# A change to a kernel

A Trainium2 kernel in Tile. Each change is traced through the code before it is run; then its result is given, and at the end why.

## The inputs

From the reference program:

~~~python
D_MODEL = 2048
BATCH = 1
SEQ = 256
DEPTH = 2
GRID_W = 64
CTX_LEN = 256
ROPE_THETA = 10000.0
NORM_EPS = 1e-6
Q_BLOCK = 128
A_HEADS = 4
A_KV_HEADS = 2
A_HEAD_DIM = 128
A_WIDTH = A_HEADS * A_HEAD_DIM
A_KV_WIDTH = A_KV_HEADS * A_HEAD_DIM
LRU_WIDTH = 512
LRU_BLOCKS = 4
LRU_CONV = 4
LRU_C = 8.0
DN_HEADS = 4
DN_HEAD_DIM = 128
DN_WIDTH = DN_HEADS * DN_HEAD_DIM
DN_CONV = 4
DN_CHUNK = 64
MLA_HEADS = 4
MLA_Q_RANK = 384
MLA_KV_RANK = 256
MLA_NOPE = 128
MLA_ROPE = 64
MLA_V = 128
MLA_WIDTH = MLA_HEADS * MLA_V
MIX_WIDTH = A_WIDTH + LRU_WIDTH + DN_WIDTH + MLA_WIDTH
IN_SPLITS = (
    A_WIDTH, A_KV_WIDTH, A_KV_WIDTH, A_WIDTH,
    LRU_WIDTH, LRU_WIDTH,
    3 * DN_WIDTH, DN_WIDTH, 4 * DN_HEADS,
    MLA_Q_RANK, MLA_KV_RANK, MLA_ROPE, MLA_WIDTH,
)
IN_WIDTH = sum(IN_SPLITS)
kernel_name = 'hybrid_parallel_heads_dit_block'
~~~

The reference program's inputs, by name, type and shape:

~~~text
x: float32 [1, 256, 2048]
c: float32 [1, 2048]
ctx: float32 [1, 256, 2048]
c_ctx: float32 [2048]
norm_w: float32 [2, 2048]
w_ada: float32 [2, 2048, 6144]
b_ada: float32 [2, 6144]
w_in: float32 [2, 2048, 5840]
w_out: float32 [2, 2048, 2048]
attn_q_norm: float32 [2, 128]
attn_k_norm: float32 [2, 128]
lru_conv_w: float32 [2, 4, 512]
lru_conv_b: float32 [2, 512]
lru_w_a: float32 [2, 2, 4, 128, 128]
lru_b_a: float32 [2, 2, 512]
lru_w_x: float32 [2, 2, 4, 128, 128]
lru_b_x: float32 [2, 2, 512]
lru_lambda: float32 [2, 2, 512]
dn_conv_w: float32 [2, 4, 1536]
dn_a_log: float32 [2, 2, 4]
dn_dt_bias: float32 [2, 2, 4]
dn_norm_w: float32 [2, 128]
mla_q_norm: float32 [2, 384]
mla_kv_norm: float32 [2, 256]
mla_w_uq: float32 [2, 384, 768]
mla_w_ukv: float32 [2, 256, 1024]
mla_q_qk_norm: float32 [2, 192]
mla_k_qk_norm: float32 [2, 192]
~~~

## The kernel

This version passes the check below. Parts that the changes do not touch are left out, as marked.

~~~python
from contextlib import ExitStack
import numpy as np
import concourse.bass as bass
import concourse.tile as tile
from concourse import mybir
from concourse._compat import with_exitstack
F32 = mybir.dt.float32
F32R = mybir.dt.float32r
BF16 = mybir.dt.bfloat16
AF = mybir.ActivationFunctionType
ALU = mybir.AluOpType
AX = mybir.AxisListType
PSUM = bass.MemoryType.PSUM
LAYERS = 2
DM = 2048
KT = 16
T = 512
TC = 256
EPS = 1e-6
TILES = (
    [f"cq{h}" for h in range(4)] + [f"ck{h}" for h in range(4)] + [f"cv{h}" for h in range(4)]
    + [f"zc{h}" for h in range(4)] + [f"zd{h}" for h in range(4)] + [f"za{h}" for h in range(4)]
# ... lines 23 to 26 left out
TIDX = {n: i for i, n in enumerate(TILES)}
# ... lines 28 to 30 left out
PRM = {}
_n = 0
for _name, _w in (("b_ada", 48), ("norm_w", 16), ("qn_a", 1), ("kn_a", 1), ("lru_cw", 16), ("lru_cb", 4),
                  ("lru_ba", 8), ("lru_bx", 8), ("lru_lam", 8), ("dn_cw", 48), ("dn_nw", 1), ("mq", 3),
                  ("mkv", 2), ("mqn", 1), ("mqr", 1), ("mkn", 1), ("mkr", 1)):
    PRM[_name] = (_n, _n + _w)
    _n += _w
NPRM = _n
CST = {}
_n = 0
for _name, _w in (("ident", 128), ("triF", 128), ("triB", 128), ("sL", 128), ("sU", 128), ("ones", 32),
                  ("permA", 128), ("permD", 128), ("halves", 32)):
    CST[_name] = (_n, _n + _w)
    _n += _w
NCST = _n
def constants():
    f = np.float32
    c = np.zeros((128, NCST), f)
    def put(name, a):
        s, e = CST[name]
        c[: a.shape[0], s:e] = a.reshape(a.shape[0], -1)
# ... lines 52 to 59 left out
    for s in (32, 64):
        same = (i // s) == (j // s)
        ms.append((same & np.where((i // s) % 2 == 0, j <= i, j >= i)).astype(f))
        mo.append(((i // (2 * s) == j // (2 * s)) & ~same).astype(f))
    put("ones", np.ones((128, 32), f))
    def partner(d, half):
        blk = d // (2 * half)
        r = d % (2 * half)
        return blk * 2 * half + (r + half) % (2 * half)
# ... lines 69 to 84 left out
    rows, cols = (t // 64).astype(f), (t % 64).astype(f)
    def tables(dim, reps):
# ... lines 87 to 97 left out
        return np.tile(cs, (reps, 1)), np.tile(sn, (reps, 1))
    rope = np.stack([np.concatenate(tables(128, 1), 1), np.concatenate(tables(64, 2), 1)])
    return c, np.concatenate(ms + mo, 1), s4, rope
class Flow:
    def __init__(self):
        self.clock, self.count = 0.0, 0
        self.tasks, self.done = [], set()
    def spawn(self, gen, delay=0.0):
        self.count += 1
        self.tasks.append([self.clock + delay, self.count, gen, None])
    def mark(self, event):
        self.done.add(event)
    def ready(self):
        for t in self.tasks:
            if t[3] is not None and t[3] in self.done:
                t[0], t[3] = self.clock, None
        return sorted((t for t in self.tasks if t[3] is None), key=lambda t: t[:2])
    def advance(self, t):
        try:
            y = next(t[2])
        except StopIteration:
            self.tasks.remove(t)
            return
        if isinstance(y, str):
            t[3] = y
        else:
            t[0] = self.clock + y
    def run(self, main):
        wait, live = None, True
        while live or self.tasks:
            q = self.ready()
            if q and q[0][0] <= self.clock:
                self.advance(q[0])
                continue
            if wait in self.done:
                wait = None
            if live and wait is None:
                try:
                    wait = next(main)
                except StopIteration:
                    live = False
                continue
            assert q, (wait, [t[3] for t in self.tasks])
            self.clock = q[0][0]
class Block:
    def __init__(self, ctx, tc, io):
        self.tc, self.nc, self.io = tc, tc.nc, io
        self.flow = Flow()
        self.last_pe = self.last_load = self.last_pool = None
        self.sb = ctx.enter_context(tc.tile_pool(name="sb", bufs=1))
        self.ps = ctx.enter_context(tc.tile_pool(name="ps", bufs=1, space=PSUM))
        self.setup()
    BUFS = {
# ... lines 151 to 153 left out
    PBUFS = {"gm": 2, "px": 6}
    def st(self, shape, tag, dtype=F32, name=None):
        return self.sb.tile(shape, dtype, tag=tag, name=name or tag, bufs=self.BUFS.get(tag, 1))
    def pt(self, shape, tag="px"):
        return self.ps.tile(shape, F32, tag=tag, name=tag, bufs=self.PBUFS[tag])
    def one(self, shape, name, dtype=F32):
        return self.sb.tile(shape, dtype, tag=name, name=name, bufs=1)
    def in_order(self, ins, us):
        self.flow.clock += us
        if self.last_pe is not None:
            self.behind(ins.ins, self.last_pe, "TensorE order")
        self.last_pe = ins.ins.name
    def mm(self, out, lhsT, rhs, start=True, stop=True, us=None):
        n = 1
        for s in rhs.shape[1:]:
            n *= s
        passes = 1 if rhs.dtype == F32R else 4
        self.in_order(self.nc.tensor.matmul(out, lhsT=lhsT, rhs=rhs, start=start, stop=stop),
                      us or max(n, 128) * passes / 2400.0)
    def tr(self, out, in_, b=0):
        n = in_.shape[0]
        self.in_order(self.nc.tensor.transpose(out, in_, self.c["ident"][b:b + n, b:b + n]), 0.107)
    def act(self, out, in_, func=AF.Identity, scale=1.0, bias=0.0, **kw):
        if func == AF.Identity and isinstance(bias, float) and bias == 0.0 and isinstance(scale, float):
            func = AF.Copy
        self.nc.scalar.activation(out=out, in_=in_, func=func, scale=scale, bias=bias, **kw)
    def tt(self, out, a, b, op, eng=None):
        i = (eng or self.nc.vector).tensor_tensor(out=out, in0=a, in1=b, op=op)
        if eng is self.nc.gpsimd:
            self.pool(i)
    def stt(self, out, in0, scalar, in1, op0, op1):
        self.nc.vector.scalar_tensor_tensor(out=out, in0=in0, scalar=scalar, in1=in1, op0=op0, op1=op1)
    def ts(self, out, in0, s1, s2, op0, op1=None, eng=None):
        if op1 is None:
            i = (eng or self.nc.vector).tensor_scalar(out=out, in0=in0, scalar1=s1, scalar2=None, op0=op0)
        else:
            i = (eng or self.nc.vector).tensor_scalar(out=out, in0=in0, scalar1=s1, scalar2=s2, op0=op0, op1=op1)
        if eng is self.nc.gpsimd:
            self.pool(i)
    def load(self, out, in_):
        i = self.nc.sync.dma_start(out=out, in_=in_).ins
        if self.last_load is not None:
            self.behind(i, self.last_load, "load order")
        self.last_load = i.name
    def behind(self, i, name, why):
        self.tc.add_manual_dep(i, name, mybir.DependencyInfo(
            mybir.DependencyClass.NoSync, mybir.DependencyReason.DATA), reason=why)
    def pool(self, ins):
        if self.last_pool is not None:
            self.behind(ins.ins, self.last_pool, "Pool order")
        self.last_pool = ins.ins.name
    def hp(self):
        return self.tc.high_priority()
    def rsqrt(self, t, n):
        self.pool(self.nc.gpsimd.tensor_tensor(out=t, in0=t, in1=self.mhalf[:, :n], op=ALU.pow))
    def setup(self):
        nc, io = self.nc, self.io
# ... lines 211 to 220 left out
        self.prm = []
# ... lines 222 to 230 left out
        self.act(th, cc, AF.Tanh, scale=0.5)
        self.stt(th, th, 1.0, cc, ALU.add, ALU.mult)
        sil = self.one([128, 32], "csil")
        self.ts(sil, th, 0.5, None, ALU.mult)
        self.csil = sil.rearrange("p (v k) -> p v k", v=2)
        self.arow = self.one([128, 128], "arow")
        nc.vector.memset(self.arow, 0.0)
        self.mod = [self.one([128, 48, 2], f"mod{l}") for l in range(LAYERS)]
        self.modA = [self.one([128, 16, 2], f"modA{l}") for l in range(LAYERS)]
        self.sp = []
    def softplus(self, x, n, w):
        a, b, z, q = (w[:, i * n:i * n + n] for i in range(4))
        self.act(a, x, AF.Abs)
        self.act(a, a, AF.Exp, scale=-1.0)
        self.ts(b, a, 2.0, None, ALU.add)
        self.nc.vector.reciprocal(out=b, in_=b)
# ... lines 247 to 249 left out
        for k in range(17, 1, -2):
            self.stt(q, q, 1.0 / k, b, ALU.add, ALU.mult)
        self.stt(q, q, 1.0, z, ALU.add, ALU.mult)
        self.ts(a, x, 0.0, None, ALU.max)
        self.stt(q, q, 2.0, a, ALU.mult, ALU.add)
        return q
    def split(self, raw, hi, lo, eng=None):
        self.act(hi, raw)
        self.tt(lo, raw, hi.bitcast(F32), ALU.subtract, eng)
    def unit_list(self):
        io, out = self.io, []
        for l in range(LAYERS):
            for u in range(4):
                out += [io["w_in"][l, TIDX[name], u] for name in self.FIRST]
            for name in self.ORDER:
                out += [io["w_in"][l, TIDX[name], u] for u in range(4)]
            out += [io["w_out"][l, f, u] for f in range(KT) for u in range(4)]
        return iter(out)
    def weights(self):
        while len(self.ahead) < 3:
            src = next(self.units, None)
            if src is None:
                break
            with self.hp():
                raw = self.st([128, 512], "raw")
                self.load(raw, src)
                hi = self.st([128, 512], "hi", F32R)
                lo = self.st([128, 512], "lo", F32R)
                self.nunit += 1
                self.split(raw, hi, lo, self.nc.gpsimd if self.nunit % self.POOL == 0 else None)
            self.ahead.append((hi, lo))
        return self.ahead.pop(0)
    def mac(self, ps, hi, lo, kk, c):
        a, b = self.hs[kk]
        w = slice((kk % 4) * 128, (kk % 4) * 128 + 128)
        self.mm(ps[:, c], hi[:, w], a[:, c], start=(kk == 0), stop=False)
        self.mm(ps[:, c], hi[:, w], b[:, c], start=False, stop=False)
        self.mm(ps[:, c], lo[:, w], a[:, c], start=False, stop=(kk == KT - 1))
    def gemm(self, t0):
        ps = self.pt([128, T], "gm")
        for u in range(4):
            hi, lo = self.weights()
            for kk in range(4 * u, 4 * u + 4):
                self.mac(ps, hi, lo, kk, slice(t0, T))
                yield
        return ps
    def gemm_multi(self, names):
        pss = [self.pt([128, T]) for g in names]
        for u in range(4):
            yield f"h{u}"
            for name, ps in zip(names, pss):
                hi, lo = self.weights()
                for kk in range(4 * u, 4 * u + 4):
                    self.mac(ps, hi, lo, kk, slice(0, T))
                    yield
            self.flow.mark(f"m{u}")
        return pss
    def ada_pe(self, l, ch):
        ps = self.pt([128, 128], "gm")
        for k in range(KT):
            with self.hp():
                raw = self.st([128, 512], "r2" if k % 2 else "c2", name="araw")
                self.load(raw, self.io["w_ada"][l, ch, k])
            for j in range(4):
                self.mm(ps[32 * j:32 * j + 2, :], self.csil[:, :, k], raw[:, 128 * j:128 * j + 128],
                        start=(k == 0), stop=(k == KT - 1), us=0.07)
            yield 0.45
        for j in range(4):
            self.act(self.arow[32 * j:32 * j + 2, :], ps[32 * j:32 * j + 2, :])
        yield 1.5
        pb = self.pt([128, 128], "gm")
        self.tr(pb, self.arow)
        self.ada_fin(l, ch * 4, pb.rearrange("p (j r) -> p j r", j=4)[:, :, 0:2])
    def ada_fin(self, l, c0, pb):
        n, w = pb.shape[1:]
        bias = self.prm[l][0]["b_ada"][:, c0:c0 + n].unsqueeze(2).to_broadcast([128, n, w])
        self.tt(self.mod[l][:, c0:c0 + n, 0:w], pb, bias, ALU.add)
    def mod_a(self, l, j):
        s = slice(4 * j, 4 * j + 4)
        nw = self.prm[l][0]["norm_w"][:, s].unsqueeze(2).to_broadcast([128, 4, 2])
        self.ts(self.modA[l][:, s, :], self.mod[l][:, 16 + 4 * j:20 + 4 * j, :], 1.0, None, ALU.add)
        self.tt(self.modA[l][:, s, :], self.modA[l][:, s, :], nw, ALU.mult)
    def ada_bg(self, items):
        for n, (l, ch, w) in enumerate(items):
            nv = 2 if l == 0 or ch < 8 else 1
            c0 = ch * 4 + 2 * w
            pe = n % 4 in self.on_pe
            acc = [] if pe else [self.st([128, 256], "aacc") for _ in range(nv)]
            for k in range(KT):
                raw = self.st([128, 256], "araw")
                i = self.nc.sync.dma_start(out=raw, in_=self.io["w_ada"][l, ch, k, :, w * 256:w * 256 + 256])
                if k == 0:
                    self.behind(i.ins, self.last_load, "load order")
                acc.append(raw)
                if pe:
                    if k % 2:
                        yield 3.0
                        if k == 1:
                            ps = self.pt([128, 128])
                        for j in range(4):
                            self.mm(ps[32 * j:32 * j + 2, :], self.csil[:, :, k - 1 + j // 2],
                                    acc[k - 1 + j // 2][:, 128 * (j % 2):128 * (j % 2) + 128],
                                    start=(k == 1), stop=(k == KT - 1), us=0.07)
                    continue
                with self.tc.high_priority(-100):
                    for v in range(nv):
                        s = self.csil[:, v, k:k + 1]
                        if k == 0:
                            self.ts(acc[v], raw, s, None, ALU.mult)
                        else:
                            self.stt(acc[v], raw, s, acc[v], ALU.mult, ALU.add)
                if k % 2:
                    yield self.pace
            if pe:
                for j in range(4):
                    self.act(self.arow[32 * j:32 * j + 2, :], ps[32 * j:32 * j + 2, :])
                yield 1.5
                pb = self.pt([128, 128])
                self.tr(pb, self.arow)
                pb = pb.rearrange("p (k i r) -> p k i r", k=2, i=2)
                self.ada_fin(l, c0, pb[:, 0, :, 0:nv])
                m = self.mod[l][:, c0:c0 + 2, 0:nv]
                self.tt(m, pb[:, 1, :, 0:nv], m, ALU.add)
            else:
                yield 4.0
                pb = yield from self.colsum([a[:, 128 * i:128 * i + 128] for a in acc[:nv] for i in range(2)])
                self.ada_fin(l, c0, pb.rearrange("p (v i) r -> p i v r", i=2)[:, 0:2, 0:nv, 0])
            self.flow.mark(f"ada{l}.{ch}.{w}")
    on_pe = ()
    def colsum(self, parts, lhsT=None, j0=0):
        p = self.pt([128, 128])
        for j, x in enumerate(parts, j0):
            k = x.shape[0]
            self.mm(p[32 * j:32 * j + 32, :], (self.c["ones"] if lhsT is None else lhsT)[0:k, :], x, us=0.07)
        return (yield from self.turn(p, j0, len(parts)))
    def turn(self, p, j0, n):
        r = slice(32 * j0, 32 * (j0 + n))
        row = self.st([128, 128], "sr", name="sr")
        self.act(row[r, :], p[r, :])
        yield 1.0
        q = self.pt([128, 128])
        self.tr(q[:, r], row[r, :], 32 * j0)
        return q.rearrange("p (j r) -> p j r", j=4)
    def ssq(self, sq, tiles=range(4), kp=slice(0, 128), lhsT=None):
        return (yield from self.colsum([sq[kp, self.tok(t)] for t in tiles], lhsT, tiles[0]))
    def rows(self, r, n):
        R = self.st([128, 4, 2 * n], "sm", F32R, name="R")
        self.nc.vector.tensor_copy(out=R[:, :, 0:n], in_=r)
        self.tt(R[:, :, n:2 * n], r, R[:, :, 0:n].bitcast(F32), ALU.subtract)
        yield 1.0
        p = self.pt([128, T])
        for t in range(4):
            self.tr(p[0:2 * n, t * 128:t * 128 + 128], R[:, t, :].bitcast(F32))
        RT = self.st([4, T], "sq", F32R, name="RT")
        self.act(RT[0:2 * n, :], p[0:2 * n, :])
        yield 1.5
        return RT
    def bc(self, RT, n, i):
        p = self.pt([128, T])
        self.mm(p, self.sel[0:2 * n, i, :], RT[0:2 * n, :])
        return p
    def sq_add(self, k, x, us=0.7):
        if k == 0:
            self.sqsum = self.pt([128, 128])
        t = self.st([128, T], "t2", name="sqx")
        self.act(t, x, AF.Square)
        yield us
        for j in range(4):
            self.mm(self.sqsum[32 * j:32 * j + 32, :], self.c["ones"], t[:, self.tok(j)], start=(k == 0),
                    stop=(k == KT - 1), us=0.07)
    def rstd(self):
        pb = yield from self.turn(self.sqsum, 0, 4)
        r = self.st([128, 4, 1], "sm", name="rx")
        self.ts(r, pb[:, :, 0:1], 1.0 / DM, EPS, ALU.mult, ALU.add)
        self.rsqrt(r.rearrange("p a b -> p (a b)"), 4)
        yield 2.0
        RT = yield from self.rows(r.to_broadcast([128, 4, 2]), 2)
        p = self.bc(RT, 2, 0)
        self.rbc = self.st([128, T], "oo", name="rbc")
        self.act(self.rbc, p)
    def make_h(self, l, k):
        hi = self.st([128, T], "h", F32R, name="hhi")
        lo = self.st([128, T], "h", F32R, name="hlo")
        u = self.xk[k]
        for half, v in ((0, 1), (1, 0)):
            c = slice(half * TC, half * TC + TC)
            a, b = self.modA[l][:, k, v:v + 1], self.mod[l][:, k, v:v + 1]
            if k % 2:
                self.ts(u[:, c], u[:, c], a, b, ALU.mult, ALU.add)
            else:
                self.act(u[:, c], u[:, c], AF.Identity, scale=a, bias=b)
        self.split(u, hi, lo)
        self.hs.append((hi, lo))
    def start0(self):
        self.xk = []
        for k in range(KT):
            with self.hp():
                x = self.st([128, T], "q2" if k < 12 else "y", name="xk")
                self.load(x, self.io["xT"][k])
            self.xk.append(x)
        self.flow.spawn(self.norm0())
        for u in range(4):
            for ch in (u, 4 + u):
                yield from self.ada_pe(0, ch)
            self.flow.spawn(self.quarter0(u))
    def norm0(self):
        for k in range(KT):
            yield from self.sq_add(k, self.xk[k])
        yield from self.rstd()
        for k in range(KT):
            self.tt(self.xk[k], self.xk[k], self.rbc, ALU.mult, self.nc.gpsimd if k % 2 else None)
        self.flow.mark("x")
    def quarter0(self, u):
        self.mod_a(0, u)
        yield "x"
        for k in range(4 * u, 4 * u + 4):
            self.make_h(0, k)
        yield 10.0
        self.flow.mark(f"h{u}")
    def start1(self):
        yield 2.0
        yield from self.rstd()
        self.xk = []
        for u in range(4):
            for k in range(4 * u, 4 * u + 4):
                x = self.st([128, T], "y", name="xk")
                self.nc.sync.dma_start(out=x, in_=self.xsrc[k])
                self.xk.append(x)
                self.tt(x, x, self.rbc, ALU.mult)
                self.make_h(1, k)
            self.flow.mark(f"h{u}")
    def conv(self, ps, w, bias, t0, tag="t2"):
        n = (T - t0) // TC
        acc = self.st([128, T], tag, name="cacc")
        self.act(acc[:, t0:], ps[:, t0:], AF.Identity, scale=w[2], bias=bias)
        a = acc[:, t0:].rearrange("p (b t) -> p b t", b=n)
        p = ps[:, t0:].rearrange("p (b t) -> p b t", b=n)
        for j, d, s in ((0, slice(2, 256), slice(0, 254)), (1, slice(1, 256), slice(0, 255)),
                        (3, slice(0, 255), slice(1, 256))):
            self.stt(a[:, :, d], p[:, :, s], w[j], a[:, :, d], ALU.mult, ALU.add)
        return acc
    def gate(self, ps):
        t0 = self.t0
        th = self.st([128, T], "t2", name="zt")
        self.act(th[:, t0:], ps[:, t0:], AF.Tanh, scale=0.5)
        return th
    def z_tile(self, g, h, ps):
        t0 = self.t0
        y = self.st([128, T], "y", name=f"y{g}{h}")
        th = self.gate(ps)
        self.stt(y[:, t0:], th[:, t0:], 1.0, ps[:, t0:], ALU.add, ALU.mult)
        self.y[g, h] = y
        self.flow.mark(f"z{g}{h}")
        return
        yield
    def zb_tile(self, n, ps):
        t0 = self.t0
        th = self.gate(ps)
        self.stt(th[:, t0:], th[:, t0:], 1.0, ps[:, t0:], ALU.add, ALU.mult)
        y = self.y["b", n]
        self.stt(y[:, t0:], th[:, t0:], 0.5, y[:, t0:], ALU.mult, ALU.mult)
        return
        yield
    def y_mul(self, g, h, o, c):
        y = self.y[g, h]
        self.stt(y[:, c], o, 0.5, y[:, c], ALU.mult, ALU.mult)
    def y_spill(self, g, h):
        i = 4 * "cda".index(g) + h
        self.nc.sync.dma_start(out=self.yd[i][:, self.t0:], in_=self.y[g, h][:, self.t0:])
    def c_gates(self, u):
        nc = self.nc
        pb = self.pt([128, 4, 128])
# ... lines 522 to 524 left out
        row = self.prm[self.l][1]
        def sm(name):
            return self.one([128, 4, 2, 4], "g_" + name)
        w = self.st([128, TC], "ct", name="gw")
# ... lines 529 to 555 left out
        G, EG, ED, EL, NB = sm("G"), sm("EG"), sm("ED"), sm("EL"), sm("NB")
# ... lines 557 to 564 left out
        DB = self.one([128, 4, 4], "g_DB")
# ... lines 566 to 569 left out
        self.act(u, ps, AF.Identity, scale=self.prm[self.l][0]["mkr"])
        sq = self.st([128, T], "sq", name="sq")
# ... lines 572 to 586 left out
        pb = yield from self.ssq(sq, kp=slice(0, 64))
# ... lines 588 to 595 left out
        acc = self.conv(ps, [cw[:, 4 * i + j:4 * i + j + 1] for j in range(4)], 0.0, t0)
# ... lines 597 to 601 left out
        sq = self.st([128, T], "sq", name="csq")
# ... lines 603 to 605 left out
    def c_keys(self, pss):
# ... lines 607 to 614 left out
        for p in range(2):
            r = rk[:, 2 * p:2 * p + 2, :]
            yield 2.5
            RT = yield from self.rows(r.rearrange("p h t -> p t h"), 2)
# ... lines 619 to 628 left out
    def cq_tile(self, h, ps):
        tl = slice(self.qt[0], 4)
        q = self.cq[h] = self.st([128, T], "q2", name=f"cq{h}")
        pb = yield from self.c_tile("q", h, ps, q)
        self.ts(self.vq[:, tl, h:h + 1], pb[:, tl, 0:1], 128 * EPS, 512 * EPS * EPS, ALU.mult, ALU.add)
        self.flow.mark(f"cq{h}")
    def cv_tile(self, h, ps):
        v = self.cv[h] = self.st([128, T], "q2", name=f"cv{h}")
        yield from self.c_tile("v", h, ps, v)
        if h == 3:
            yield 4.0
        self.flow.mark(f"cv{h}")
    def tok(self, t):
        return slice(t * 128, t * 128 + 128)
    def b4(self, m):
        return m.unsqueeze(1).to_broadcast([128, 4, 128])
    def c_lower(self):
        nc, gg = self.nc, self.gg
        C = self.st([128, 2, 4, 4, 32], "p4", name="C")
        self.E, self.LLT = [], []
        for t in range(4):
            tok = self.tok(t)
            GT = self.st([128, 2, 4, 128], "p4", name="GT")
# ... lines 652 to 654 left out
            B = self.st([128, 4, 128], "e", name="B")
# ... lines 656 to 663 left out
            E = self.st([128, 4, 128], "c2", name="E")
# ... lines 665 to 674 left out
            LLT = self.st([128, 4, 128], "r2", name="LLT")
# ... lines 676 to 687 left out
    def c_sub(self):
        nc = self.nc
        L = self.st([128, 32, 32], "p4", name="Ls")
        X = self.st([128, 32, 32], "p4", name="Xs")
        self.pool(nc.gpsimd.dma_start(out=L, in_=self.ls.rearrange("s (b r) c -> (s b) r c", b=4)))
        eng = nc.gpsimd
# ... lines 694 to 711 left out
    def c_at(self, t):
        pq = self.pt([128, 4, 128])
        pe = self.pt([128, 4, 128])
        tok = self.tok(t)
        for h in range(4):
            self.mm(pq[:, h, :], self.ck[h][:, tok], self.cq[h][:, tok])
        for h in range(4):
            self.tr(pe[:, h, :], self.E[t][:, h, :])
        A = self.E[t]
        self.act(A, pe)
        self.tt(A, A, pq, ALU.mult)
    def c_level(self, t):
        nc = self.nc
        b4 = self.b4
        FG = self.st([128, 8, 128], "p4", name="FG")
# ... lines 727 to 732 left out
        FF = self.st([128, 8, 128], "p4", name="FF")
# ... lines 734 to 738 left out
        F, FT = FF[:, 0:4, :], FF[:, 4:8, :]
        LLT = self.LLT[t]
        for lev in range(2):
# ... lines 742 to 744 left out
            Z, YT = FG[:, 0:4, :], FG[:, 4:8, :]
# ... lines 746 to 748 left out
            P = self.st([128, 4, 128], "r2", name="P")
# ... lines 750 to 761 left out
            else:
                for h in range(4):
                    self.mm(py[:, h, :], P[:, h, :], YT[:, h, :])
                X = self.st([128, 4, 128], "c2", name="XT")
                self.tt(X, FT, py, ALU.add)
        self.XT.append(X)
    def c_bk(self, t):
        gg = self.gg
        tok = self.tok(t)
        out = [self.st([128, 8, 128], "p4", name="bk") for _ in range(2)]
        for c, g, s in ((self.cv, "bh", slice(0, 4)), (self.ck, "ED", slice(4, 8))):
            p = self.pt([128, 4, 128])
            for h in range(4):
                self.tr(p[:, h, :], c[h][:, tok])
            for d in range(2):
                self.tt(out[d][:, s, :], p, gg[g][:, t, d, :].unsqueeze(2).to_broadcast([128, 4, 128]), ALU.mult)
        self.bk[t] = out
# ... lines 779 to 797 left out
    def c_lane(self, d):
        s = None
        for si, t in enumerate(((0, 1, 2, 3), (1, 0, 3, 2))[d]):
            if si == 2:
                self.flow.mark(f"half{d}")
                yield "lat"
            s = yield from self.c_step(d, t, si, s)
# ... lines 805 to 808 left out
        tok = self.tok(t)
# ... lines 810 to 867 left out
        sq = self.st([128, 128], "rt", name="osq")
# ... lines 869 to 879 left out
        self.act(o, po, AF.Identity, scale=self.prm[self.l][0]["dn_nw"])
# ... lines 881 to 888 left out
        n, S = len(chains), {}
# ... lines 890 to 903 left out
    def a_score(self, c):
        nk, rs = c["nk"], c["rs"]()
        S = self.pt([128, T])
# ... lines 907 to 912 left out
        P = self.st([128, T], "e", name="P")
        self.act(P[:, :nk], S[:, :nk], AF.Exp, scale=rs, bias=m[:, 1:2], accum_out=m[:, 2:3])
        self.nc.vector.reciprocal(out=m[:, 3:4], in_=m[:, 2:3])
        self.ts(P[:, :nk], P[:, :nk], m[:, 3:4], None, ALU.mult)
        return P
    def a_turn(self, c, P):
        nt = c["nk"] // 128
        pt = self.pt([128, 4, 128])
        for i in range(nt):
            self.tr(pt[:, i, :], P[:, i * 128:i * 128 + 128])
        PT = self.st([128, 4, 128], "r2", name="PT")
        self.act(PT[:, :nt, :], pt[:, :nt, :])
        return PT
    def a_out(self, c, PT):
        nt = c["nk"] // 128
        po = self.pt([128, 128])
        for i in range(nt):
            self.mm(po, c["v"](i), PT[:, i, :], start=(i == 0), stop=(i == nt - 1))
        g, h, t = c["to"]
        self.y_mul(g, h, po, self.tok(t))
        if t == 3:
            self.y_spill(g, h)
            self.flow.mark(f"{g}{h}")
    def rope_tab(self, i):
        t = self.st([128, 2, TC], "oo", name="rope")
        self.nc.sync.dma_start(out=t, in_=self.io["rope"][i].rearrange("p (a t) -> p a t", a=2))
        return t
    def rope(self, x, perm, tab):
        lat = x[:, TC:T]
        pp = self.pt([128, TC])
        self.mm(pp, self.c[perm], lat)
        t = self.st([128, TC], "rt")
        self.tt(t, pp, tab[:, 1, :], ALU.mult)
        self.tt(lat, lat, tab[:, 0, :], ALU.mult)
        self.tt(lat, lat, t, ALU.add)
    def ak_tile(self, g, ps):
        prm = self.prm[self.l][0]
# ... lines 950 to 957 left out
        self.act(k, ps, AF.Identity, scale=prm["kn_a"])
        sq = self.st([128, T], "sq", name="sq")
# ... lines 960 to 962 left out
        pb = yield from self.ssq(sq)
        self.ts(rk[:, :, g:g + 1], pb[:, :, 0:1], 1.0 / 128, EPS, ALU.mult, ALU.add)
        self.rope(k, "permA", self.atab)
        if g == 1:
            self.rsqrt(rk.rearrange("p t g -> p (t g)"), 8)
            yield 3.5
            RT = yield from self.rows(rk, 2)
# ... lines 970 to 974 left out
    def av_tile(self, g, ps):
        u = self.st([128, T], "sq", name="vu")
        self.act(u, ps)
        yield 1.5
        pt = self.pt([128, 4, 128])
        for t in range(4):
            self.tr(pt[:, t, :], u[:, t * 128:t * 128 + 128])
        self.act(self.aV[:, :, g, :], pt)
        self.flow.mark(f"av{g}")
# ... lines 984 to 988 left out
        sq = self.st([128, T], "sq", name="sq")
        self.act(sq[:, t0:], ps[:, t0:], AF.Square)
        yield 2.0
        pb = yield from self.ssq(sq, qt)
# ... lines 993 to 997 left out
    def a_chains(self):
        out = []
        for h in range(4):
            g = h // 2
            for t in self.qt:
                out.append(dict(
                    nk=TC if t < 2 else T, rs=lambda h=h, t=t: self.ars[:, h, t:t + 1],
                    qk=lambda h=h, g=g, t=t: [(self.aQ[h][:, self.tok(t)], self.aK[g])],
                    v=lambda i, g=g: self.aV[:, i, g, :], to=("a", h, t),
                    after=("ak", "av1", f"aq{h}", f"za{h}")))
        return out
    def dkv_tile(self, i, ps):
# ... lines 1010 to 1018 left out
        sq = self.st([128, T], "t2", name="sq")
# ... lines 1020 to 1023 left out
        pb = yield from self.ssq(self.dsk)
# ... lines 1025 to 1027 left out
        RT = yield from self.rows(sk.to_broadcast([128, 4, 2]), 2)
# ... lines 1029 to 1042 left out
        sq = self.st([128, T], "t2", name="sq")
# ... lines 1044 to 1049 left out
        pb = yield from self.ssq(self.dsq, self.qt)
        self.ts(self.dvq[:, tl], pb[:, tl, 0:1], 192 * EPS / 384, 192 * EPS * EPS, ALU.mult, ALU.add)
        self.flow.mark("dq")
    def d_group(self):
        yield "scan"
        yield "dkv"
        yield "dq"
        self.dtab = self.rope_tab(1)
        self.dp = {}
        for p in range(2):
            yield from self.d_pair(p)
            self.flow.mark(f"dp{p}")
    def d_weights(self, p):
        nc, l = self.nc, self.l
        prm = self.prm[l][0]
# ... lines 1065 to 1076 left out
    def d_pair(self, p):
        prm = self.prm[self.l][0]
# ... lines 1079 to 1082 left out
        KN = [self.st([128, T], "q2", name="KN") for _ in range(2)]
        KR = self.st([128, T], "c2", name="KR")
        V = self.st([128, 4, 2, 128], "p4", name="dV")
# ... lines 1086 to 1112 left out
        QN = [self.st([128, T], "q2", name="QN") for _ in range(2)]
        QR = self.st([128, T], "c2", name="QR")
# ... lines 1115 to 1137 left out
        RT = yield from self.rows(rk, 2)
# ... lines 1139 to 1145 left out
    def d_chains(self):
        out = []
        for h in range(4):
            p, hh = divmod(h, 2)
            r = slice(64 * hh, 64 * hh + 64)
            for t in self.qt:
                def qk(p=p, hh=hh, r=r, t=t):
                    KN, KR, QN, QR = self.dp[p][0:4]
                    return [(QN[hh][:, self.tok(t)], KN[hh]), (QR[r, self.tok(t)], KR[r, :])]
# ... lines 1155 to 1160 left out
        prm = self.prm[self.l][0]
# ... lines 1162 to 1173 left out
    def bx_tile(self, n, ps):
        nc, t0 = self.nc, self.t0
        prm = self.prm[self.l][0]
# ... lines 1177 to 1182 left out
        xs = self.conv(ps, [cw[:, 4 * n + j:4 * n + j + 1] for j in range(4)], prm["lru_cb"][:, n:n + 1], 0, "r2")
# ... lines 1184 to 1222 left out
        self.tt(y[:, t0:], hs[0][:, t0:], hs[1][:, t0:], ALU.add)
        self.y["b", n] = y
        self.flow.mark(f"b{n}")
    POOL = 1000
    FIRST = ["krab"] + [f"ck{h}" for h in range(4)] + ["ak0"]
    ORDER = (["ak1", "av0", "av1", "aq0", "za0", "aq1", "za1", "aq2", "za2", "aq3", "za3"]
             + [f"cq{h}" for h in range(4)] + [f"cv{h}" for h in range(4)] + [f"zc{h}" for h in range(4)]
             + ["dkv0", "dkv1", "dq0", "dq1", "dq2", "zd0", "zd1", "bx0", "bx1", "zd2", "zd3", "bx2", "bx3"]
             + [f"zb{h}" for h in range(4)])
    AFTER = {"cq2": "a1", "cv0": "a3", "zc0": "a1", "zc2": "a3", "dkv0": "half0", "dq0": "lat", "zd2": "scan",
             "bx0": "scan", "bx2": "d1", "zb0": "b3"}
    def layer(self, l):
        nc, flow = self.nc, self.flow
        self.l = l
        self.qt = [0, 1, 2, 3] if l < LAYERS - 1 else [2, 3]
        self.t0 = 0 if l < LAYERS - 1 else TC
        self.yd = self.tc.dram_tile([12, 128, T], F32, name=f"yd{l}")
        self.hs, self.y, self.cq, self.cv = [], {}, {}, {}
        self.vq = self.one([128, 4, 4], "vq")
        flow.done = {e for e in flow.done if e.startswith("ada")}
        flow.spawn(self.start0() if l == 0 else self.start1())
        pss = yield from self.gemm_multi(self.FIRST)
        if l == 0:
            self.pace = 2.8
            flow.spawn(self.ada_bg([(0, ch, w) for ch in range(8, 12) for w in range(2)]
                                   + [(1, 4 * a + j, w) for j in range(4) for a in range(2) for w in range(2)]))
        else:
            self.pace = 4.0
            flow.spawn(self.ada_bg([(1, ch, w) for ch in range(8, 12) for w in range(2)]))
        flow.spawn(self.krab(pss[0]))
        flow.spawn(self.ak_tile(0, pss[5]))
        flow.spawn(self.c_keys(pss[1:5]))
        flow.spawn(self.c_scan())
        flow.spawn(self.d_group())
        flow.spawn(self.attend(self.a_chains()))
        flow.spawn(self.attend(self.d_chains()))
        todo = {"ak": self.ak_tile, "av": self.av_tile, "aq": self.aq_tile, "cq": self.cq_tile, "cv": self.cv_tile,
                "dkv": self.dkv_tile, "dq": self.dq_tile, "bx": self.bx_tile, "zb": self.zb_tile}
        for name in self.ORDER:
            if name in self.AFTER and (l == 0 or name != "dkv0"):
                yield self.AFTER[name]
            g, i = name[:-1], int(name[-1])
            ps = yield from self.gemm(self.t0 if g in ("cq", "dq", "aq") or g[0] == "z" else 0)
            flow.spawn(todo[g](i, ps) if g in todo else self.z_tile(g[1], i, ps))
        yield "d3"
        self.pace = 2.0
        yield from self.out_proj(l)
    def out_proj(self, l):
        nc, t0, flow = self.nc, self.t0, self.flow
# ... lines 1272 to 1284 left out
        for f in range(KT):
# ... lines 1286 to 1296 left out
            else:
                nc.sync.dma_start(out=self.io["out"][f], in_=xo[:, TC:])
        if l == 0:
            self.xsrc = x1d
            for j in range(4):
                for a in range(2):
                    yield f"ada1.{4 * a + j}.1"
                self.mod_a(1, j)
    def stream(self):
        self.xsrc = self.io["xT"]
        self.units, self.ahead, self.nunit = self.unit_list(), [], 0
        for l in range(LAYERS):
            yield from self.layer(l)
    def run(self):
        self.flow.run(self.stream())
@with_exitstack
def block_kernel(ctx: ExitStack, tc: tile.TileContext, io):
    Block(ctx, tc, io).run()
def layout(i):
    L = LAYERS
    a = {}
    a["xT"] = np.concatenate([i["ctx"][0], i["x"][0]], 0).T.reshape(KT, 128, T)
    a["cc"] = np.concatenate([i["c"][0].reshape(KT, 128).T, i["c_ctx"].reshape(KT, 128).T], 1)
    a["w_ada"] = i["w_ada"].reshape(L, KT, 128, 12, 512).transpose(0, 3, 1, 2, 4)
    w = i["w_in"]
    cols = []
    for n in TILES:
# ... lines 1324 to 1343 left out
    def fm(x):
        return x.reshape(L, -1, 128).transpose(0, 2, 1)
    def taps(x):
        return x.reshape(L, 4, -1, 128).transpose(0, 3, 2, 1).reshape(L, 128, -1)
    one = np.ones((L, 16, 1), np.float32)
# ... lines 1349 to 1363 left out
def kernel(**inputs):
# ... lines 1365 to 1368 left out
    io = {}
    for name, a in arrays.items():
        io[name] = nc.dram_tensor(name, a.shape, mybir.dt.from_np(a.dtype), kind="ExternalInput").ap()
    io["out"] = nc.dram_tensor("out", (KT, 128, TC), F32, kind="ExternalOutput").ap()
# ... lines 1373 to 1378 left out
~~~

## The check

Each version is built for the chip and then run in the instruction-level simulator with its race detector on. The run must end, and the outputs must be finite and agree with the reference within bounds. A version can fail by a data race, a semaphore race, a deadlock, NaN or inf, wrong values, a read of memory that it has not written, or a refusal by the build. The simulator fills memory that was never written with NaN and refuses most reads of bytes that still belong to an earlier tile. Tile gives a tile its slot at its first write; tiles of one tag take their slots in the order in which the code first writes them, while other ready work may be reordered; a deadlock over slots is found when the kernel is built. The race detector takes semaphore waits and drains, with what follows from them, as order. Queue order serves between TensorE's matmuls and transposes, except in the row-tile case below; on another engine it does not order a compute instruction's write after an earlier compute instruction's read, whatever the distance. It also counts as data races, when nothing orders them, two engines on one PSUM bank and 32-partition quadrant, reads included; two matmuls from different row tiles of one tiling mode into one bank and quadrant; and two Pool instructions in which different Q7 cores both read or both write the same 16 partitions, the cores being counted from each operand's start partition. A wait on an engine's compute instruction covers its earlier compute instructions. Most reads of SBUF or PSUM bytes last written under another tensor's name are refused, padding included.

## Change 1, to the kernel above

~~~diff
--- before.py
+++ after.py
@@ -38,7 +38,7 @@
 NPRM = _n
 CST = {}
 _n = 0
-for _name, _w in (("ident", 128), ("triF", 128), ("triB", 128), ("sL", 128), ("sU", 128), ("ones", 32),
+for _name, _w in (("ident", 128), ("triF", 128), ("triB", 128), ("sL", 128), ("sU", 128), ("ones", 128),
                   ("permA", 128), ("permD", 128), ("halves", 32)):
     CST[_name] = (_n, _n + _w)
     _n += _w
@@ -61,7 +61,7 @@
         same = (i // s) == (j // s)
         ms.append((same & np.where((i // s) % 2 == 0, j <= i, j >= i)).astype(f))
         mo.append(((i // (2 * s) == j // (2 * s)) & ~same).astype(f))
-    put("ones", np.ones((128, 32), f))
+    put("ones", np.ones((128, 128), f))
     def partner(d, half):
         blk = d // (2 * half)
         r = d % (2 * half)
@@ -233,8 +233,6 @@
         sil = self.one([128, 32], "csil")
         self.ts(sil, th, 0.5, None, ALU.mult)
         self.csil = sil.rearrange("p (v k) -> p v k", v=2)
-        self.arow = self.one([128, 128], "arow")
-        nc.vector.memset(self.arow, 0.0)
         self.mod = [self.one([128, 48, 2], f"mod{l}") for l in range(LAYERS)]
         self.modA = [self.one([128, 16, 2], f"modA{l}") for l in range(LAYERS)]
         self.sp = []
@@ -253,14 +251,15 @@
         self.ts(a, x, 0.0, None, ALU.max)
         self.stt(q, q, 2.0, a, ALU.mult, ALU.add)
         return q
-    def split(self, raw, hi, lo, eng=None):
+    def split(self, raw, hi, lo):
         self.act(hi, raw)
-        self.tt(lo, raw, hi.bitcast(F32), ALU.subtract, eng)
+        self.tt(lo, raw, hi.bitcast(F32), ALU.subtract)
     def unit_list(self):
         io, out = self.io, []
         for l in range(LAYERS):
-            for u in range(4):
-                out += [io["w_in"][l, TIDX[name], u] for name in self.FIRST]
+            for g in range(0, KT, self.GROUP[l]):
+                c = slice(g % 4 * 128, (g % 4 + self.GROUP[l]) * 128)
+                out += [io["w_in"][l, TIDX[name], g // 4, :, c] for name in self.FIRST]
             for name in self.ORDER:
                 out += [io["w_in"][l, TIDX[name], u] for u in range(4)]
             out += [io["w_out"][l, f, u] for f in range(KT) for u in range(4)]
@@ -271,17 +270,18 @@
             if src is None:
                 break
             with self.hp():
-                raw = self.st([128, 512], "raw")
+                n = src.shape[1]
+                raw = self.st([128, 512], "raw")[:, 0:n]
                 self.load(raw, src)
-                hi = self.st([128, 512], "hi", F32R)
-                lo = self.st([128, 512], "lo", F32R)
-                self.nunit += 1
-                self.split(raw, hi, lo, self.nc.gpsimd if self.nunit % self.POOL == 0 else None)
+                hi = self.st([128, 512], "hi", F32R)[:, 0:n]
+                lo = self.st([128, 512], "lo", F32R)[:, 0:n]
+                self.split(raw, hi, lo)
             self.ahead.append((hi, lo))
         return self.ahead.pop(0)
     def mac(self, ps, hi, lo, kk, c):
         a, b = self.hs[kk]
-        w = slice((kk % 4) * 128, (kk % 4) * 128 + 128)
+        j = kk % (hi.shape[1] // 128)
+        w = slice(j * 128, j * 128 + 128)
         self.mm(ps[:, c], hi[:, w], a[:, c], start=(kk == 0), stop=False)
         self.mm(ps[:, c], hi[:, w], b[:, c], start=False, stop=False)
         self.mm(ps[:, c], lo[:, w], a[:, c], start=False, stop=(kk == KT - 1))
@@ -295,14 +295,14 @@
         return ps
     def gemm_multi(self, names):
         pss = [self.pt([128, T]) for g in names]
-        for u in range(4):
-            yield f"h{u}"
-            for name, ps in zip(names, pss):
+        n = self.GROUP[self.l]
+        for g in range(0, KT, n):
+            yield f"h{g + n - 1}"
+            for ps in pss:
                 hi, lo = self.weights()
-                for kk in range(4 * u, 4 * u + 4):
+                for kk in range(g, g + n):
                     self.mac(ps, hi, lo, kk, slice(0, T))
                     yield
-            self.flow.mark(f"m{u}")
         return pss
     def ada_pe(self, l, ch):
         ps = self.pt([128, 128], "gm")
@@ -319,38 +319,28 @@
         yield 1.5
         pb = self.pt([128, 128], "gm")
         self.tr(pb, self.arow)
-        self.ada_fin(l, ch * 4, pb.rearrange("p (j r) -> p j r", j=4)[:, :, 0:2])
-    def ada_fin(self, l, c0, pb):
-        n, w = pb.shape[1:]
-        bias = self.prm[l][0]["b_ada"][:, c0:c0 + n].unsqueeze(2).to_broadcast([128, n, w])
-        self.tt(self.mod[l][:, c0:c0 + n, 0:w], pb, bias, ALU.add)
-    def mod_a(self, l, j):
-        s = slice(4 * j, 4 * j + 4)
-        nw = self.prm[l][0]["norm_w"][:, s].unsqueeze(2).to_broadcast([128, 4, 2])
-        self.ts(self.modA[l][:, s, :], self.mod[l][:, 16 + 4 * j:20 + 4 * j, :], 1.0, None, ALU.add)
+        pb = pb.rearrange("p (j r) -> p j r", j=4)
+        for w in range(2):
+            self.ada_fin(l, ch, w, pb[:, 2 * w:2 * w + 2, 0:2])
+    def ada_fin(self, l, ch, w, pb):
+        c0 = 16 * w + 2 * ch if ch < 8 else 4 * ch + 2 * w
+        v = pb.shape[2]
+        bias = self.prm[l][0]["b_ada"][:, c0:c0 + 2].unsqueeze(2).to_broadcast([128, 2, v])
+        self.tt(self.mod[l][:, c0:c0 + 2, 0:v], pb, bias, ALU.add)
+    def mod_a(self, l, e):
+        s = slice(2 * e, 2 * e + 2)
+        nw = self.prm[l][0]["norm_w"][:, s].unsqueeze(2).to_broadcast([128, 2, 2])
+        self.ts(self.modA[l][:, s, :], self.mod[l][:, 16 + 2 * e:18 + 2 * e, :], 1.0, None, ALU.add)
         self.tt(self.modA[l][:, s, :], self.modA[l][:, s, :], nw, ALU.mult)
     def ada_bg(self, items):
-        for n, (l, ch, w) in enumerate(items):
+        for l, ch, w in items:
             nv = 2 if l == 0 or ch < 8 else 1
-            c0 = ch * 4 + 2 * w
-            pe = n % 4 in self.on_pe
-            acc = [] if pe else [self.st([128, 256], "aacc") for _ in range(nv)]
+            acc = [self.st([128, 256], "aacc") for _ in range(nv)]
             for k in range(KT):
                 raw = self.st([128, 256], "araw")
                 i = self.nc.sync.dma_start(out=raw, in_=self.io["w_ada"][l, ch, k, :, w * 256:w * 256 + 256])
                 if k == 0:
                     self.behind(i.ins, self.last_load, "load order")
-                acc.append(raw)
-                if pe:
-                    if k % 2:
-                        yield 3.0
-                        if k == 1:
-                            ps = self.pt([128, 128])
-                        for j in range(4):
-                            self.mm(ps[32 * j:32 * j + 2, :], self.csil[:, :, k - 1 + j // 2],
-                                    acc[k - 1 + j // 2][:, 128 * (j % 2):128 * (j % 2) + 128],
-                                    start=(k == 1), stop=(k == KT - 1), us=0.07)
-                    continue
                 with self.tc.high_priority(-100):
                     for v in range(nv):
                         s = self.csil[:, v, k:k + 1]
@@ -360,27 +350,16 @@
                             self.stt(acc[v], raw, s, acc[v], ALU.mult, ALU.add)
                 if k % 2:
                     yield self.pace
-            if pe:
-                for j in range(4):
-                    self.act(self.arow[32 * j:32 * j + 2, :], ps[32 * j:32 * j + 2, :])
-                yield 1.5
-                pb = self.pt([128, 128])
-                self.tr(pb, self.arow)
-                pb = pb.rearrange("p (k i r) -> p k i r", k=2, i=2)
-                self.ada_fin(l, c0, pb[:, 0, :, 0:nv])
-                m = self.mod[l][:, c0:c0 + 2, 0:nv]
-                self.tt(m, pb[:, 1, :, 0:nv], m, ALU.add)
-            else:
-                yield 4.0
-                pb = yield from self.colsum([a[:, 128 * i:128 * i + 128] for a in acc[:nv] for i in range(2)])
-                self.ada_fin(l, c0, pb.rearrange("p (v i) r -> p i v r", i=2)[:, 0:2, 0:nv, 0])
+            yield self.rest
+            pb = yield from self.colsum([a[:, 128 * i:128 * i + 128] for a in acc for i in range(2)])
+            self.ada_fin(l, ch, w, pb.rearrange("p (v i) r -> p i v r", i=2)[:, 0:2, 0:nv, 0])
             self.flow.mark(f"ada{l}.{ch}.{w}")
-    on_pe = ()
+    rest = 9.0
     def colsum(self, parts, lhsT=None, j0=0):
         p = self.pt([128, 128])
         for j, x in enumerate(parts, j0):
             k = x.shape[0]
-            self.mm(p[32 * j:32 * j + 32, :], (self.c["ones"] if lhsT is None else lhsT)[0:k, :], x, us=0.07)
+            self.mm(p[32 * j:32 * j + 32, :], (self.c["ones"] if lhsT is None else lhsT)[0:k, 0:32], x, us=0.07)
         return (yield from self.turn(p, j0, len(parts)))
     def turn(self, p, j0, n):
         r = slice(32 * j0, 32 * (j0 + n))
@@ -415,30 +394,29 @@
         self.act(t, x, AF.Square)
         yield us
         for j in range(4):
-            self.mm(self.sqsum[32 * j:32 * j + 32, :], self.c["ones"], t[:, self.tok(j)], start=(k == 0),
+            self.mm(self.sqsum[32 * j:32 * j + 32, :], self.c["ones"][:, 0:32], t[:, self.tok(j)], start=(k == 0),
                     stop=(k == KT - 1), us=0.07)
     def rstd(self):
-        pb = yield from self.turn(self.sqsum, 0, 4)
-        r = self.st([128, 4, 1], "sm", name="rx")
-        self.ts(r, pb[:, :, 0:1], 1.0 / DM, EPS, ALU.mult, ALU.add)
-        self.rsqrt(r.rearrange("p a b -> p (a b)"), 4)
+        v = self.st([128, 128], "sr", name="var")
+        self.ts(v, self.sqsum, 1.0 / DM, EPS, ALU.mult, ALU.add)
+        self.act(v, v, AF.Sqrt)
+        r = self.st([32, T], "sq", name="rms")
+        for j in range(4):
+            self.nc.vector.reciprocal(out=r[:, self.tok(j)], in_=v[32 * j:32 * j + 32, :])
         yield 2.0
-        RT = yield from self.rows(r.to_broadcast([128, 4, 2]), 2)
-        p = self.bc(RT, 2, 0)
+        p = self.pt([128, T])
+        self.mm(p, self.c["ones"][0:32, :], r)
         self.rbc = self.st([128, T], "oo", name="rbc")
-        self.act(self.rbc, p)
-    def make_h(self, l, k):
+        self.act(self.rbc, p, scale=1.0 / 32)
+    def make_h(self, l, k, x):
         hi = self.st([128, T], "h", F32R, name="hhi")
         lo = self.st([128, T], "h", F32R, name="hlo")
-        u = self.xk[k]
         for half, v in ((0, 1), (1, 0)):
             c = slice(half * TC, half * TC + TC)
             a, b = self.modA[l][:, k, v:v + 1], self.mod[l][:, k, v:v + 1]
-            if k % 2:
-                self.ts(u[:, c], u[:, c], a, b, ALU.mult, ALU.add)
-            else:
-                self.act(u[:, c], u[:, c], AF.Identity, scale=a, bias=b)
-        self.split(u, hi, lo)
+            self.stt(x[:, c], x[:, c], a, self.rbc[:, c], ALU.mult, ALU.mult)
+            self.act(hi[:, c], x[:, c], AF.Identity, bias=b)
+            self.stt(lo[:, c], x[:, c], b, hi[:, c].bitcast(F32), ALU.add, ALU.subtract)
         self.hs.append((hi, lo))
     def start0(self):
         self.xk = []
@@ -448,36 +426,42 @@
                 self.load(x, self.io["xT"][k])
             self.xk.append(x)
         self.flow.spawn(self.norm0())
-        for u in range(4):
-            for ch in (u, 4 + u):
-                yield from self.ada_pe(0, ch)
-            self.flow.spawn(self.quarter0(u))
+        self.arow = self.st([128, 128], "ct", name="arow")
+        self.nc.vector.memset(self.arow, 0.0)
+        yield 13.0
+        for e in range(8):
+            yield from self.ada_pe(0, e)
+            self.flow.spawn(self.eighth0(e))
     def norm0(self):
         for k in range(KT):
             yield from self.sq_add(k, self.xk[k])
         yield from self.rstd()
-        for k in range(KT):
-            self.tt(self.xk[k], self.xk[k], self.rbc, ALU.mult, self.nc.gpsimd if k % 2 else None)
         self.flow.mark("x")
-    def quarter0(self, u):
-        self.mod_a(0, u)
+    def eighth0(self, e):
+        self.mod_a(0, e)
         yield "x"
-        for k in range(4 * u, 4 * u + 4):
-            self.make_h(0, k)
-        yield 10.0
-        self.flow.mark(f"h{u}")
+        for k in range(2 * e, 2 * e + 2):
+            self.make_h(0, k, self.xk[k])
+        yield 4.0
+        self.flow.mark(f"h{2 * e + 1}")
     def start1(self):
+        xs = []
+        def load(k):
+            xs.append(self.st([128, T], "y", name="xk"))
+            self.nc.sync.dma_start(out=xs[k], in_=self.xsrc[k])
+        for k in range(6):
+            load(k)
         yield 2.0
         yield from self.rstd()
-        self.xk = []
-        for u in range(4):
-            for k in range(4 * u, 4 * u + 4):
-                x = self.st([128, T], "y", name="xk")
-                self.nc.sync.dma_start(out=x, in_=self.xsrc[k])
-                self.xk.append(x)
-                self.tt(x, x, self.rbc, ALU.mult)
-                self.make_h(1, k)
-            self.flow.mark(f"h{u}")
+        for e in range(8):
+            for w in range(2):
+                yield f"ada1.{e}.{w}"
+            self.mod_a(1, e)
+            for k in range(2 * e, 2 * e + 2):
+                if k >= 6:
+                    load(k)
+                self.make_h(1, k, xs[k])
+            self.flow.mark(f"h{2 * e + 1}")
     def conv(self, ps, w, bias, t0, tag="t2"):
         n = (T - t0) // TC
         acc = self.st([128, T], tag, name="cacc")
@@ -1223,7 +1207,7 @@
         self.tt(y[:, t0:], hs[0][:, t0:], hs[1][:, t0:], ALU.add)
         self.y["b", n] = y
         self.flow.mark(f"b{n}")
-    POOL = 1000
+    GROUP = (2, 4)
     FIRST = ["krab"] + [f"ck{h}" for h in range(4)] + ["ak0"]
     ORDER = (["ak1", "av0", "av1", "aq0", "za0", "aq1", "za1", "aq2", "za2", "aq3", "za3"]
              + [f"cq{h}" for h in range(4)] + [f"cv{h}" for h in range(4)] + [f"zc{h}" for h in range(4)]
@@ -1243,9 +1227,9 @@
         flow.spawn(self.start0() if l == 0 else self.start1())
         pss = yield from self.gemm_multi(self.FIRST)
         if l == 0:
-            self.pace = 2.8
+            self.pace = 2.3
             flow.spawn(self.ada_bg([(0, ch, w) for ch in range(8, 12) for w in range(2)]
-                                   + [(1, 4 * a + j, w) for j in range(4) for a in range(2) for w in range(2)]))
+                                   + [(1, e, w) for e in range(8) for w in range(2)]))
         else:
             self.pace = 4.0
             flow.spawn(self.ada_bg([(1, ch, w) for ch in range(8, 12) for w in range(2)]))
@@ -1298,13 +1282,9 @@
                 nc.sync.dma_start(out=self.io["out"][f], in_=xo[:, TC:])
         if l == 0:
             self.xsrc = x1d
-            for j in range(4):
-                for a in range(2):
-                    yield f"ada1.{4 * a + j}.1"
-                self.mod_a(1, j)
     def stream(self):
         self.xsrc = self.io["xT"]
-        self.units, self.ahead, self.nunit = self.unit_list(), [], 0
+        self.units, self.ahead = self.unit_list(), []
         for l in range(LAYERS):
             yield from self.layer(l)
     def run(self):
@@ -1317,7 +1297,10 @@
     a = {}
     a["xT"] = np.concatenate([i["ctx"][0], i["x"][0]], 0).T.reshape(KT, 128, T)
     a["cc"] = np.concatenate([i["c"][0].reshape(KT, 128).T, i["c_ctx"].reshape(KT, 128).T], 1)
-    a["w_ada"] = i["w_ada"].reshape(L, KT, 128, 12, 512).transpose(0, 3, 1, 2, 4)
+    wa = i["w_ada"].reshape(L, KT, 128, 3 * DM)
+    a["w_ada"] = np.concatenate([wa[..., :2 * DM].reshape(L, KT, 128, 2, 8, 256).transpose(0, 4, 1, 2, 3, 5)
+                                .reshape(L, 8, KT, 128, 512),
+                                wa[..., 2 * DM:].reshape(L, KT, 128, 4, 512).transpose(0, 3, 1, 2, 4)], 1)
     w = i["w_in"]
     cols = []
     for n in TILES:
~~~

### Trace

1. Hunks in order.
- `ones` widens from 32 to 128 columns; `NCST` grows by 96.
- `arow` leaves `setup`.
- `split` loses `eng`.
- `unit_list`, `weights`, `mac` and `gemm_multi` group FIRST by `GROUP = (2, 4)`, slice raw/hi/lo to `0:n`, use events `h{g+n-1}` and drop the `m{u}` marks.
- `ada_pe`, `ada_fin` and `mod_a` use new column maps; `ada_bg` loses its PE path and gains `rest`.
- `colsum` and `sq_add` slice `ones[..., 0:32]`.
- `rstd` is rewritten: tags sr, sq, px, oo; Sqrt, four reciprocals, one matmul.
- `make_h` folds `rbc` in.
- `start0` allocates `arow` in tag ct; `eighth0` replaces `quarter0`.
- `start1` preloads six y tiles and waits on ada events.
- Item order and pace change, the `out_proj` tail goes, and `w_ada` gets a new layout.

2. Weight units. Layer 0, n=2: g=0 gives c=0:256, unit 0. g=2 gives 256:512, unit 0. g=6 gives 256:512, unit 1. g=14 gives 256:512, unit 3. In `mac`, `j = kk % 2`: kk=2 gives j=0, source columns 256:384, which equals the old `(kk%4)*128`. kk=15 gives j=1, columns 384:512. Layer 1, n=4 gives c=0:512, as before. Counts are 8×6 and 4×6 on both the list and the consumer. `split` reads only the `0:n` that the load wrote. The indices agree.

3. Events. Layer 0 waits for h1, h3, …, h15, and `eighth0(e)` marks `h{2e+1}`. Layer 1 waits for h3, h7, h11, h15, which `start1` marks. Is `self.hs` appended in k order? If several `eighth0` tasks wait on "x", `ready` gives them the same clock and sorts by spawn count. Later ones run after their own `ada_pe`, and `mod_a` precedes `yield "x"`. A task that yields "x" after the mark is released at the next `ready()`. Order holds. No printed line or `AFTER` entry waits on `m{u}`.

4. Modulation layout. The first 4096 columns reshape to (2, 8, 256): shift or scale, eighth, columns. After the transpose, chunk e holds shift columns 256e.. at 0:256 and scale columns 2048+256e.. at 256:512. For w=0, `c0 = 2*ch` is shift tiles 2e and 2e+1. For w=1, `16+2*ch` is the scale tiles. Chunks 8 to 11 start at column 4096+512(ch−8), which is tile 4·ch; ch=8, w=1 gives 34. `mod_a(l, e)` reads 16+2e:18+2e, written by (e, w=1). In `ada_bg`, `acc` no longer collects raw tiles, so `for a in acc` yields 2·nv parts, the old count. The map is consistent throughout.

5. The `out_proj` tail: the waits on `ada1.*.1` and `mod_a(1, j)` reappear in `start1` for each e and both w. `flow.done` keeps the "ada" events across layers. If layer 0's `ada_bg` is unfinished, the layer 1 instance shares aacc and araw with it. With pace 2.3 and rest 9.0 an item costs 18.4+9+1=28.4 against 22.4+4+1=27.4 before, so 24 items end about 24 µs later. Any overrun is now waited per eighth, and layer 1's `ada_bg` spawns only after h15, which needs ada1.7.1, the last item. The two instances never overlap.

6. `rstd` values. `sqsum[32j+r, tok]` holds the sum of squares of token tile j, copied over 32 rows. `v` becomes sqrt(mean+EPS) on all 128×128 elements. `r[:, tok(j)]` is written for j=0..3, covering [32, 512]. The matmul with `ones[0:32, :]` sums 32 equal rows into 128 partitions by 512 columns, one bank, and `scale=1/32` restores the value. `act` turns this into Copy with a float scale. The skill page "ScalarE: Activation LUTs" gives a measured sqrt error of 58 ULP at most on [1,2), about 7e-6, against a loose generation budget. That is small for an RMS scale.

7. Are the new operands legal? `reciprocal(out=r[0:32], in_=v[32j:32j+32])` has one SBUF input, starting on a quadrant boundary, with the output at quadrant 0. The skill page "VectorE: DVE Perf Modes" ties both the build refusal and the hang to inputs that start in different partitions, and its held rule treats input and output start quadrants separately. A single input satisfies the input condition. The in-to-out shift over 32 partitions is new in the printed code and stays a small build risk. In `make_h` each `stt` has x, `rbc` or `hi`, and a [128,1] scalar, all at partition 0. `lo` is written as F32R by VectorE as `split` writes it, now through `scalar_tensor_tensor`. The matmul has fp32 on both sides.

8. PSUM and row tiles. The K=32 matmul is the only writer of `p`, with start and stop set. `v` is read from `sqsum` by VectorE after the stop matmuls, a tracked dependency. In `ada_pe` the two `ada_fin` reads of `pb` are both on VectorE, and together cover j=0..3, r=0:2. `self.tr(pb, self.arow)` wrote all of `pb`. No two engines meet unordered on one bank.

9. px slots. The `pss` tiles take six of six px slots at first write, which comes after "h1". In layer 0, h1 follows "x", which follows `rstd`, so `sqsum` and `p` are first written earlier and their readers depend on nothing later. `ada_pe` uses gm. In layer 1, could `colsum` need a px slot while all six `pss` are live? That happens only if `ada_bg` still runs after h3 of layer 1: the `pss` readers wait on h15, which would need the later `colsum` and `turn` tiles, a cycle. Timing decides it. The FIRST and ORDER gemms cost 16×3×512/2400 = 10.2 µs each on the flow clock. `ada_bg` starts after FIRST; 40 ORDER gemms give 410 µs and 16 output gemms 164 µs, 574 µs in all, before other matmuls and waits. Attention, DeltaNet, fp32 four-pass matmuls, transposes and the AFTER waits add to this, and each yield in `ada_bg` also slips by the step granularity. The old code needed about 658 µs and waited explicitly; the new one needs about 682 µs with the wait moved after `rstd`. The remaining clock lies in omitted functions, so the sum cannot be formed. This suspicion stays open.

10. `make_h`. x becomes x·a·rbc, hi = round(x+b), lo = (x+b) − hi. This equals the old normalise, modulate, split. `rbc` is written before "x" or inside `start1`. In-place writes across engines are ordered by Tile.

11. `arow` in tag ct. The memset writes all of it before the first `ada_pe`. Its last read is the transpose of e=7, before h15, and the next printed ct tile (`gw`) comes after `gemm_multi`. `ada_pe` runs only in layer 0. Lines of `setup` are left out.

12. y slots in `start1`. Six loads are issued before `rstd`. The old code cycled 16 tiles through the tag. With at least six slots free of later-dependent readers this closes; with fewer, load k waits on `make_h`, which needs only `rstd` and mod, with no sync-queue instruction after the loads unless `ada_bg` is unfinished. `BUFS` and the y use in `out_proj` are left out.

13. Space and `ones`. Constants grow 384 bytes per partition and the 512-byte `arow` allocation goes. The sm and sq uses fit existing sizes. Other readers of `ones` may sit in omitted functions (c_gates, c_out and others), and those lines are not judged.

14. Weighing. No printed line gives a certain fault. The open risks, in order: a px slot deadlock if `ada_bg` overruns into layer 1, then a refusal of the partition-shifted reciprocal. The riskiest new access is `make_h(1, k)` reading mod and modA, closed by `yield f"ada1.{e}.{w}"`. The forecast is a pass.

Verdict before the run: it passes the check (chance of passing: 66 in 100).

### Result

The version passed the check.

## Why change 1 passed

A near version failed with a data race:

~~~text
PsumBankConflict: PSUM bank conflict (core 0): PE WRITE(px_272) and the earlier PE WRITE(px_272) both use PSUM bank 5, partitions 0-31, and nothing orders them: the earlier instruction is PE instruction #89 and engine PE is only synchronized with PE instructions through #76. PSUM collision: two Tensor Engine matmuls from different row tiles (stationary operands at SBUF partitions 0 and 32, tiling mode 32x128) write the same PSUM bank quadrant (partitions 0-127 and 0-127) without ordering. The PE array runs different row tiles of one tiling mode concurrently; on trn2 this is NRT error 1004 (PSUM_COLLISION) at 4 or more fp32 columns per matmul and silently wrong sums at 1-2 columns.
[cut]
~~~

From that version to this one:

~~~diff
--- before.py
+++ after.py
@@ -400,15 +400,13 @@
         v = self.st([128, 128], "sr", name="var")
         self.ts(v, self.sqsum, 1.0 / DM, EPS, ALU.mult, ALU.add)
-        r = self.st([128, 128], "sr", name="rms")
-        self.act(r, v, AF.Sqrt)
-        self.nc.vector.reciprocal(out=r, in_=r)
-        self.ts(r, r, 1.0 / 32, None, ALU.mult)
+        self.act(v, v, AF.Sqrt)
+        r = self.st([32, T], "sq", name="rms")
+        for j in range(4):
+            self.nc.vector.reciprocal(out=r[:, self.tok(j)], in_=v[32 * j:32 * j + 32, :])
         yield 2.0
         p = self.pt([128, T])
-        for j in range(4):
-            b = slice(32 * j, 32 * j + 32)
-            self.mm(p[:, self.tok(j)], self.c["ones"][b, :], r[b, :])
+        self.mm(p, self.c["ones"][0:32, :], r)
         self.rbc = self.st([128, T], "oo", name="rbc")
-        self.act(self.rbc, p)
+        self.act(self.rbc, p, scale=1.0 / 32)
     def make_h(self, l, k, x):
         hi = self.st([128, T], "h", F32R, name="hhi")
~~~

The riskiest place is the broadcast in `rstd`. There the rms of four token tiles sits in four partition quadrants of `v`, and its reciprocal must reach all 128 partitions of one PSUM tile `p`, [128, 512] fp32, one 2 KiB bank.

The near version issued four K=32 matmuls, `self.mm(p[:, self.tok(j)], self.c["ones"][b, :], r[b, :])`, with stationary operands at partitions 0, 32, 64 and 96. These are four row tiles writing one bank on partitions 0-127. `in_order` adds only a NoSync edge, so queue order alone stood between them. The message reports this: two PE writes to px_272 in bank 5, from partitions 0 and 32, the starts of `b` for j=0 and j=1. The rule is in the message, and the Trainium skill, "PSUM — Partial Sum Buffer", agrees: different row tiles may not access one bank at once, and software must synchronize them.

This version first gathers the quadrants on VectorE with `reciprocal(out=r[:, self.tok(j)], in_=v[32 * j:32 * j + 32, :])`, into partitions 0-31. The single `self.mm(p, self.c["ones"][0:32, :], r)` is then the only writer of `p`, from one row tile, and `scale=1.0 / 32` undoes the sum of 32 equal rows. The four matmuls of `sq_add` share a bank safely, since they use K=128 from partition 0 and write different quadrants.

The trace in hindsight. Step 8 decided it: "The K=32 matmul is the only writer of `p`". Step 9 is right in "40 ORDER gemms give 410 µs": ORDER holds 11+4+4+4+13+4 = 40 names at 10.24 µs. In "16 output gemms 164 µs" the count follows from `unit_list`, but the cost was assumed, since the body of `out_proj` is mostly left out. Its totals of 658 and 682 µs overlook `self.pace = 2.0`, which shortens every item still running once `out_proj` starts. Step 12's "no sync-queue instruction after the loads" is about what `make_h` waits for; `load(k)` for k≥6 and the weight loads do follow on that queue. Step 13 is false in naming sm: the new `rstd` uses sr and sq and drops its sm tile. The result settles the px slot cycle (9), the y slots (12) and the build's acceptance of the partition-shifted reciprocal (7); the chip was not run. Steps 9, 11, 12 and 13 rested on left-out lines.

To carry over. When a change adds matmuls with K below 128, list each stationary operand's start partition and the PSUM bank and quadrants it writes. Different start partitions of one tiling mode writing one bank and quadrant need a real wait or an explicit drain, separate PSUM tiles, or data gathered to one start partition first.
